# A change to a kernel

A Trainium2 kernel in raw Bass. Each change is traced through the code before it is run; then its result is given, and at the end why.

## The inputs

From the reference program:

~~~python
D_MODEL = 1024
BATCH = 1
SEQ = 1024
DEPTH = 1
CHUNK = 64
QUERY_BLOCK = 128
FOX_HEAD_DIM = 64
N_FOX_HEADS = (D_MODEL // 2) // FOX_HEAD_DIM
D_FOX = N_FOX_HEADS * FOX_HEAD_DIM
GDN_HEAD_DIM = 128
N_GDN_HEADS = (D_MODEL // 2) // GDN_HEAD_DIM
D_GDN = N_GDN_HEADS * GDN_HEAD_DIM
D_MIX = D_FOX + D_GDN
CONV_K = 4
D_FF = 4 * D_MODEL
EPS = 1e-6
PROJ_SIZES = (D_FOX, D_FOX, D_FOX, N_FOX_HEADS, D_GDN, D_GDN, D_GDN, N_GDN_HEADS, N_GDN_HEADS, D_GDN)
D_PROJ = sum(PROJ_SIZES)
kernel_name = "fox_gdn_hymba_sandwich_block"
_drawn_inputs = setup_inputs
def setup_inputs(seed: int = 0) -> dict:
    key = jax.random.key(seed)
    ks = jax.random.split(key, 16)
    f32 = jnp.float32
    def gain(k, n):
        return 1.0 + 0.1 * jax.random.normal(k, (n,), f32)
    x = jax.random.normal(ks[0], (BATCH, SEQ, D_MODEL), f32)
    pre_mix_norm = gain(ks[1], D_MODEL)
    w_in = jax.random.normal(ks[2], (D_MODEL, D_PROJ), f32) * D_MODEL ** -0.5
    fox_f_bias = 3.0 + 0.5 * jax.random.normal(ks[3], (N_FOX_HEADS,), f32)
    fox_out_norm = gain(ks[4], FOX_HEAD_DIM)
    gdn_conv_w = jax.random.normal(ks[5], (CONV_K, 3 * D_GDN), f32) * CONV_K ** -0.5
    gdn_a_log = jnp.log(jax.random.uniform(ks[6], (N_GDN_HEADS,), f32, 1.0, 16.0))
    dt = jnp.exp(jax.random.uniform(ks[7], (N_GDN_HEADS,), f32, np.log(1e-3), np.log(1e-1)))
    gdn_dt_bias = dt + jnp.log(-jnp.expm1(-dt))
    gdn_out_norm = gain(ks[8], GDN_HEAD_DIM)
    w_out = jax.random.normal(ks[9], (D_MIX, D_MODEL), f32) * D_MIX ** -0.5
    post_mix_norm = gain(ks[10], D_MODEL)
    pre_mlp_norm = gain(ks[11], D_MODEL)
    w_up = jax.random.normal(ks[12], (D_MODEL, D_FF), f32) * D_MODEL ** -0.5
    w_down = jax.random.normal(ks[13], (D_FF, D_MODEL), f32) * D_FF ** -0.5
    post_mlp_norm = gain(ks[14], D_MODEL)
    return {"x": x, "pre_mix_norm": pre_mix_norm, "w_in": w_in, "fox_f_bias": fox_f_bias,
            "fox_out_norm": fox_out_norm, "gdn_conv_w": gdn_conv_w, "gdn_a_log": gdn_a_log,
            "gdn_dt_bias": gdn_dt_bias, "gdn_out_norm": gdn_out_norm, "w_out": w_out,
            "post_mix_norm": post_mix_norm, "pre_mlp_norm": pre_mlp_norm, "w_up": w_up,
            "w_down": w_down, "post_mlp_norm": post_mlp_norm}
def setup_inputs(seed=0):
    import zlib
    import numpy as np
    out = dict(_drawn_inputs(seed))
    spreads = {}
    factors = {}
    for name, (base, spread) in spreads.items():
        noise = np.random.default_rng([zlib.crc32(name.encode()), seed]).standard_normal(out[name].shape)
        drawn = base * np.exp(spread * noise) if base else spread * noise
        out[name] = __import__('jax').numpy.asarray(drawn.astype(out[name].dtype))
    for name, factor in factors.items():
        out[name] = (out[name] * factor).astype(out[name].dtype)
    return out
~~~

## The kernel

This version passes the check below. Parts that the changes do not touch are left out, as marked.

~~~python
from contextlib import ExitStack
import itertools
import concourse.bass as bass
from concourse import mybir
F32 = mybir.dt.float32
F32R = mybir.dt.float32r
BF16 = mybir.dt.bfloat16
ALU = mybir.AluOpType
ACT = mybir.ActivationFunctionType
AX_X = mybir.AxisListType.X
P = 128
SEQ = 1024
D = 1024
KT = D // P
NT = SEQ // P
# ... lines 16 to 18 left out
CHUNK = 128
NCHUNK = SEQ // CHUNK
FOX_HEADS, FOX_DIM = 8, 64
GDN_HEADS, GDN_DIM = 4, 128
# ... lines 23 to 40 left out
PAIR_KINDS = [("FV", 0), ("GZ", 0), ("GQ", 0), ("FQ", 0), ("GK", 0), ("FK", 0), ("GV", 0),
# ... lines 42 to 50 left out
HT = NT // 2
IDENT, DECAY_MASK, LEVEL_MASK = 0, 1, 2
N_CONST = 2 + LEVELS
def numbered(names):
    return {name: n + 1 for n, name in enumerate(names)}
# ... lines 56 to 71 left out
    return what in ACT_READS or (what == "XR" and lev < LEVELS - 1)
FOX_TILES = [(h, hh, qb) for h in range(GDN_HEADS) for hh in range(2) for qb in range(NT)]
NFT = len(FOX_TILES)
# ... lines 75 to 81 left out
def at(engine, time, *item):
    PLAN[engine].append((time, item))
# ... lines 84 to 90 left out
        h, what, g, lev = name
        at("pe", t, "fill", name)
        if what in ("k", "q"):
# ... lines 94 to 105 left out
        if what in ("knT", "kbT", "qnT"):
# ... lines 107 to 110 left out
        if what in ("v", "z", "k", "q", "fv") and g == 1 and h + 1 < GDN_HEADS:
# ... lines 112 to 114 left out
def plan_scan(h):
    length = PHASE if h + 1 < GDN_HEADS else LAST_PHASE
    for c in range(NCHUNK):
        t = (h + 1) * PHASE + (c + 0.3) * length / NCHUNK
        last = h == GDN_HEADS - 1
# ... lines 120 to 131 left out
        if c % 4 == 3:
            tail = ("gdn", h, c // 4)
            at("dve", t + 4.0, "tail_mean", tail)
            at("pool", t + 4.1, "tail_power", tail)
            for k in range(4):
                at("dve", t + (6.0 + 0.4 * k if last else 8.0 + 2.0 * k), "tail_norm", "gdn", (h, c - 3 + k))
def fox_weight(i):
    return 1.6 + 0.27 * FOX_TILES[i][2]
def plan_fox():
    total, share = sum(fox_weight(i) for i in range(NFT)), 0.84
    starts, done = [], 0.0
    for i in range(NFT + 2):
        part = done / total
        starts.append(FOX_START + part / share * (GDN_HEADS * PHASE - FOX_START) if part < share
                      else GDN_HEADS * PHASE + (part - share) / (1 - share) * LAST_PHASE)
        done += fox_weight(i) if i < NFT else 2.5
    at("act", 0.0, "k_hi", 0)
    at("dve", 0.0, "k_lo", 0)
    for i in range(NFT):
        b, nxt, end = starts[i], starts[i + 1], starts[i + 2]
        nk = FOX_TILES[i][2] + 1
        n, qb = divmod(i, NT)
# ... lines 154 to 163 left out
        if qb >= 4:
            at("pe", u, "turn", i, 1)
            at("dve" if FOX_CHUNK[(i, 1)] % 2 else "act", u + 0.55, "copy", i, 1)
        at("pe", u + 0.01, "pv", i, 0)
        v = max(nxt + 0.92 * length, u + 1.7)
        if qb >= 4:
# ... lines 170 to 176 stand in the diff
        if qb == 2 and 1 <= n < 2 * GDN_HEADS - 1:
            at("sp", b, "load", "fox", n + 1)
        if qb % HT == HT - 1:
# ... lines 180 to 187 stand in the diff
plan_fox()
ORDER = {engine: [item for _, item in sorted(items, key=lambda x: x[0])] for engine, items in PLAN.items()}
def numbered_of(engine, *kinds):
    return numbered([item for item in ORDER[engine] if item[0] in kinds])
FILLS = [item[1] for item in ORDER["pe"] if item[0] == "fill"]
FILL = numbered(FILLS)
ACT_PREP = numbered_of("act", "square", "read", "gl", "decay")
DVE_PREP = numbered_of("dve", "mean", "scale", "kb", "read")
POOL_PREP = numbered_of("pool", "power", "decay", "kd", "kbg", "qd", "level", "R0")
TAILS = [item[1] for item in ORDER["pool"] if item[0] == "tail_power"]
TAIL = numbered(TAILS)
MEAN = numbered([item[1] for item in ORDER["dve"] if item[0] == "tail_mean"])
NORM_SUM = numbered_of("dve", "mean")
# ... lines 201 to 220 stand in the diff
    return (6, 7, 5, 4, 3) if f < IN_PRE else (1, 6, 7, 5, 2, 4, 3)
IN_SPLIT_ORDER, IN_UP_ORDER = list(IN_BEFORE), list(IN_BEFORE)
for _f in range(NPAIR):
    IN_SPLIT_ORDER += [(_f, i) for i in in_turns(_f)]
    IN_UP_ORDER += [(_f, i) for i in ((1, 6, 5, 7, 2, 4, 3) if _f == NPAIR - 1 else in_turns(_f))]
IN_UP, IN_SPLIT = numbered(IN_UP_ORDER), numbered(IN_SPLIT_ORDER)
# ... lines 227 to 234 left out
def in_splits_after(f, i):
    if f + 1 == NPAIR:
        return ()
    count, target = IN_SPLIT[(0, 3)], 0
    for g in range(f + 1):
        for j in in_turns(g):
            count = max(count, target)
            target = IN_SPLIT[(g + 1, j)] if (g + 1, j) not in IN_BEFORE else 0
            if (g, j) == (f, i):
                return IN_SPLIT_ORDER[count:max(count, target)]
# ... lines 245 to 253 left out
def wide(ap, n):
    return ap.unsqueeze(2).to_broadcast([ap.shape[0], ap.shape[1], n])
def stacked(ap, n):
    return ap.unsqueeze(1).to_broadcast([ap.shape[0], n, ap.shape[1]])
def build(nc, x, pre_mix_norm, w_in, fox_f_bias, fox_out_norm, gdn_conv_w, gdn_a_log,
# ... lines 259 to 265 left out
    with ExitStack() as ctx:
        def sem(name):
            return ctx.enter_context(nc.semaphore(name))
        ps = ctx.enter_context(nc.psum_tensor("ps", [P, 8 * 512], F32))
        def banks(first, count=1):
            return ps[:, first * 512:(first + count) * 512]
        def placed(name, at, shape, dt=F32):
            return nc.alloc_sbuf_tensor_at(name, shape, dt, offset=at)
        HK = KT // 2
# ... lines 275 to 279 left out
        fox_norm_row = placed("fox_norm_row", 144320, [P, FOX_DIM])
# ... lines 281 to 311 left out
        i_bt_hi = {i: placed(f"i_bt_hi{i}", at, [P, HK, HALF], F32R) for i, at in I_BT_AT.items()}
        i_bt_lo = {i: placed(f"i_bt_lo{i}", at + 8192, [P, HK, HALF], F32R) for i, at in I_BT_AT.items()}
# ... lines 314 to 317 left out
        i_ring_hi = {r: placed(f"i_ring_hi_{r}", at, [P, HK, P], F32R) for r, at in I_RING_AT.items()}
        i_ring_lo = {r: placed(f"i_ring_lo_{r}", at + 2048, [P, HK, P], F32R) for r, at in I_RING_AT.items()}
# ... lines 320 to 329 left out
        v_tok = [placed(f"v_tok{s}", 32896 - 4096 * s, [P, NT, P]) for s in range(2)]
# ... lines 331 to 339 left out
        k_first = placed("k_first", 159680, [P, SEQ], F32R)
        k_split = [placed(f"k_split{s}", 110720 + 4096 * s, [P, SEQ], F32R) for s in range(2)]
        cum_row = [placed(f"cum_row{s}", at, [P, SEQ]) for s, at in enumerate((123008, 118912))]
        probs = [placed(f"probs{s}", 127104 + 4096 * s, [P, SEQ]) for s in range(2)]
        probs_t = [placed(f"probs_t{s}", 135296 + 2048 * s, [P, 4, P]) for s in range(2)]
        q_hi = [placed(f"q_hi{s}", 139392 + 512 * s, [P, P], F32R) for s in range(2)]
# ... lines 346 to 352 stand in the diff
        sums = placed("sums", 146944, [P, 2, 4])
        means = placed("means", 146880, [P, 2, 4])
        powers = placed("powers", 146912, [P, 2, 4])
        row_min = placed("row_min", SMALL + 64, [P, 2])
        row_sum = placed("row_sum", SMALL + 128, [P, 2, NT])
        fox_ss = placed("fox_ss", SMALL + 192, [P, 2, NT])
        fox_rr = placed("fox_rr", SMALL + 256, [P, 2, NT])
        fox_ms = placed("fox_ms", SMALL + 320, [P, 2, NT])
# ... lines 361 to 379 left out
        r_inv = placed("r_inv", 221120, [P, 2, 4, P])
        xb = placed("xb", 225216, [P, 2, 4, P])
        gate_ps = banks(6, 2)
        turned_ps = banks(4)
        fills = [banks(1), banks(2), banks(3)]
        scan_ps, late_scan, fox_s = banks(0), banks(1), banks(4, 2)
# ... lines 386 to 392 stand in the diff
            return bank(f).rearrange("p (t d) -> p t d", t=4)
        def turned_gates(row):
            return turned_ps.rearrange("p (t r) -> p t r", r=P)[:, :, row:row + GDN_HEADS].rearrange("p t h -> p h t")
        def side(f, s):
            return (o_top if s == 0 else o_bot)[f % 2]
# ... lines 398 to 405 left out
        def mixed_fox(half, h):
            return mixed_half[half][:, :, h * P:(h + 1) * P]
        def mixed_gdn(half, h):
            return mixed_half[half][:, :, D_FOX + h * P:D_FOX + (h + 1) * P]
# ... lines 410 to 476 left out
        q_ready = sem("q_ready")
        fox_scored = sem("fox_scored")
        fox_max = sem("fox_max")
        fox_exp = sem("fox_exp")
        fox_turned = sem("fox_turned")
# ... lines 482 to 488 stand in the diff
        tail_mean = sem("tail_mean")
        tail_power = sem("tail_power")
        z_normed = sem("z_normed")
        mixed_ready = sem("mixed_ready")
        w_out_hi = sem("w_out_hi")
# ... lines 494 to 501 left out
        I_BT = numbered([(5, 0), (3, 0), (5, 1), (3, 1), (6, 0), (7, 0), (6, 1), (7, 1), (4, 2)])
# ... lines 503 to 514 left out
        POST = numbered(POST_ORDER)
        def x_banks(t):
            return banks(6 if t % 2 == 0 else 2, 2)
        def i_bank(f, which):
            return banks(4 * (f % 2) + "abcd".index(which))
# ... lines 520 to 547 left out
        def heads_over(eng):
            eng.wait_ge(mixed_ready, len(NORMS))
# ... lines 550 to 658 left out
        UP, SPLIT = numbered(UP_ORDER), numbered(SPLIT_ORDER)
# ... lines 660 to 668 left out
        def splits_after(f, i):
            if f + 1 == FP:
                return ()
            count, target = SPLIT[(0, 3)], 0
            for g in range(f + 1):
                for j in up_turns(g):
                    count = max(count, target)
# ... lines 676 to 715 left out
        NSTEP = len(PASSES) * FP
# ... lines 717 to 746 left out
        def _(sp):
# ... lines 748 to 816 left out
            def load_kk(n):
                h, hh = divmod(n, 2)
# ... lines 819 to 823 left out
            def load_q2(n):
                h, hh = divmod(n, 2)
# ... lines 826 to 1014 left out
        def _(act):
# ... lines 1016 to 1073 left out
            def tap0(f, s):
# ... lines 1075 to 1086 left out
                nc.scalar.activation(conv_y[s][:, :], side(f, s)[:, 0:SEQ], ACT.Copy, scale=conv_tap(f, s, 0)).then_inc(tap0_done, 1)
            def post(f, s):
                kind, _ = PAIR_KINDS[f]
# ... lines 1090 to 1098 left out
                else:
                    nc.scalar.activation(tile, tile, ACT.Copy, scale=FOX_DIM ** -0.5).then_inc(post_done, 1)
            for t in range(NT):
# ... lines 1102 to 1104 left out
                nc.scalar.activation(x_sq[:, :], x_in[t % 6][:, :], ACT.Square, accum_out=x_ss[:, t:t + 1]).then_inc(x_square, 1)
# ... lines 1106 to 1109 left out
                if t == 5:
                    act.wait_ge(gate_w_loaded, 48)
                    nc.scalar.activation(gate_w_hi[:, :, :], gate_w[:, :, :], ACT.Copy).then_inc(gate_w_hi_ready, 1)
# ... lines 1113 to 1153 left out
            def gates_out(half):
                act.wait_ge(gate_turned, 2 + half)
                act.wait_ge(gates_copied, 2 * half + 2)
                for kind, row in ((G_EXP, ROW_G), (G_REST, ROW_REST)):
                    nc.scalar.activation(gates_all[:, kind, :, half * HT:(half + 1) * HT], turned_gates(row), ACT.Exp).then_inc(gates_exp, 1)
            def k_hi(n):
# ... lines 1160 to 1164 left out
                nc.scalar.activation(k_parts(n)[:, :], kk_raw[:, :], ACT.Copy).then_inc(k_hi_ready, 1)
            def g_last_out(p):
# ... lines 1167 to 1169 left out
                last = decay[:, :, :].rearrange("p t d -> p (t d)")[:, CHUNK - 1::CHUNK]
                nc.scalar.activation(g_last[p % 2][:, :], last, ACT.Exp).then_inc(act_prep, 1)
# ... lines 1172 to 1176 left out
            def square(name):
                p, what, g, _ = name
# ... lines 1179 to 1184 left out
                nc.scalar.activation((kn if what == "k" else qn)[:, :, :], bank4(FILL[name] - 1), ACT.Square).then_inc(act_prep, 1)
            def read(name):
                p, what, g, _ = name
                s, four = p % 2, slice(4 * g, 4 * g + 4)
                if what == "mask":
                    act.wait_ge(filled, FILL[name])
                    for i, tile in enumerate(level_masks(g)):
                        done = nc.scalar.activation(tile, bank4(FILL[name] - 1)[:, i, :], ACT.Copy)
                    done.then_inc(act_prep, 1)
                    return
                dst = {"fv": v_tok[s][:, four, :], "z": z_tok[s][:, four, :], "knT": knT[:, :, :], "qnT": qnT[:, :, :], "kbT": kbT[:, :, :],
# ... lines 1196 to 1199 left out
                if what == "z" and g == 0 and p >= 2:
                    act.wait_ge(mixed_ready, NORM[("gdn", (p - 2, NT - 1))])
                if what == "fv" and g == 0 and p >= 2:
                    act.wait_ge(fox_pv, last_chunk(16 * (p - 1) - 1) + 1)
                nc.scalar.activation(dst, bank4(FILL[name] - 1), ACT.Copy).then_inc(act_prep, 1)
            def p_chunk(i, c):
# ... lines 1206 to 1210 left out
                nc.scalar.activation(probs_t[0][:, 0:nb, :], fox_t(n)[:, 0:nb * P].rearrange("p (t d) -> p t d", t=nb), ACT.Copy).then_inc(pt_act, 1)
            def queries(i):
                n, qb = i // NT, i % NT
                if qb == 0:
# ... lines 1215 to 1219 left out
                nc.scalar.activation(q_hi[i % 2][:, :], q2[n % 2][:, qb * P:(qb + 1) * P], ACT.Copy).then_inc(q_hi_ready, 1)
            def fox_exps(i):
                nk = (FOX_TILES[i][2] + 1) * P
                n, qb = divmod(i, NT)
                act.wait_ge(fox_max, i + 1)
                if n >= 2 and qb % HT == 0:
                    act.wait_ge(tail_mean, MEAN[("fox", n - 2, qb // HT)])
                nc.scalar.activation(probs[i % 2][:, 0:nk], probs[i % 2][:, 0:nk], ACT.Exp, bias=row_min[:, i % 2:i % 2 + 1], scale=-1.0,
# ... lines 1228 to 1243 stand in the diff
                    act.wait_ge(late_out, LATE_OUT[(h, c)])
                    src = late_scan[:, 0:P]
                else:
                    act.wait_ge(state_ready, h * NCHUNK + c + 1)
                    src = scan_ps[:, 2 * P:3 * P]
                nc.scalar.activation(mixed_gdn(c // HT, h)[:, c % HT, :], src, ACT.Copy).then_inc(o_read, 1)
            def gdn_square(h, c):
                n = h * NCHUNK + c
                act.wait_ge(o_read, n + 1)
                if h >= 1 and c % HT == 0:
                    act.wait_ge(tail_mean, MEAN[("gdn", h - 1, c // HT)])
                if n >= 1:
                    act.wait_ge(gdn_square_done, n)
                nc.scalar.activation(sq_gdn[:, :], mixed_gdn(c // HT, h)[:, c % HT, :], ACT.Square,
                                     accum_out=gdn_ss[:, c:c + 1]).then_inc(gdn_square_done, 1)
            def w_hi_part(c):
# ... lines 1260 to 1263 left out
                nc.scalar.activation(big_hi[:, :, c * P:(c + 1) * P], w_out_raw[c % 7][:, :, :], ACT.Copy).then_inc(w_out_hi, 1)
            heads = iter(ORDER["act"])
            def take(count):
                for item in itertools.islice(heads, count):
                    kind, n = item[:2]
# ... lines 1269 to 1323 left out
            def m_hi_part(t):
# ... lines 1325 to 1327 left out
                nc.scalar.activation(m_hi[t % 2][:, :, :], mixed_banks(t).rearrange("p (k m) -> p k m", k=KT), ACT.Copy).then_inc(m_hi_ready, 1)
            def out_square(t):
# ... lines 1330 to 1332 left out
                nc.scalar.activation(y_buf[t % 2][:, :], out_banks(t), ACT.Square, accum_out=o_ss[:, t:t + 1]).then_inc(o_square, 1)
            def x_new_square(t):
                act.wait_ge(x_new_ready, t + 1)
                nc.scalar.activation(y_buf[t % 2][:, :], x_t[t % 2][:, :], ACT.Square, accum_out=o_ss[:, NT + t:NT + t + 1]).then_inc(o_square, 1)
            def h2_out(t):
                act.wait_ge(h2_turned, t + 1)
                if t < HT:
                    cols = slice(t * P, (t + 1) * P)
                    turned = banks(6, 2).rearrange("p (k m) -> p k m", k=KT)
                    nc.scalar.activation(ba_hi[:, :, cols], turned, ACT.Copy).then_inc(h2_hi_ready, 1)
                    nc.scalar.activation(h_raw[:, :, cols], turned, ACT.Copy).then_inc(h2_raw_ready, 1)
                else:
                    cols = slice((t - HT) * P, (t - HT + 1) * P)
                    nc.scalar.activation(h_b22[:, :, cols], banks(7).rearrange("p (k m) -> p k m", k=HK), ACT.Copy).then_inc(h2_raw_ready, 1)
            def up_hi(f, i):
# ... lines 1348 to 1364 left out
                nc.scalar.activation(ring_hi[r][:, :, :], up_weights(f, i), ACT.Copy).then_inc(u_hi_ready, 1)
            def bt_hi_part(i, part):
# ... lines 1367 to 1378 left out
                nc.scalar.activation(bt_hi[i][:, :, cols], bt_raw[i][:, :, cols], ACT.Copy).then_inc(bt_hi_ready, 1)
# ... lines 1380 to 1523 left out
        def _(dve):
# ... lines 1525 to 1589 left out
            def gates(n):
# ... lines 1591 to 1595 left out
                elif n == 1:
                    nc.vector.scalar_tensor_tensor(out=gate_y[g_rows, :], in0=gate_y[g_rows, :], scalar=0.0, in1=gate_u[g_rows, :],
                                                   op0=ALU.max, op1=ALU.add).then_inc(gate_dve, 1)
                elif n == 2:
                    dve.wait_ge(gate_dve, 2)
                    nc.vector.tensor_scalar(gate_y[g_rows, :], gate_y[g_rows, :], row_a[g_rows, 1:2], -1.0, ALU.mult, ALU.mult).then_inc(gate_dve, 1)
                elif n == 3:
                    dve.wait_ge(gate_dve, 3)
                    dve.wait_ge(keep_loaded, 16)
                    nc.vector.tensor_tensor_scan(gate_rows[:, :], keep[:, :], gate_y[:, :], 0.0, ALU.mult, ALU.add).then_inc(gate_dve, 1)
# ... lines 1606 to 1611 left out
            def gates_out(half):
                dve.wait_ge(gate_turned, 2 + half)
                cols = slice(half * HT, (half + 1) * HT)
                nc.vector.tensor_copy(gates_all[:, BETA, :, cols], turned_gates(ROW_BETA)).then_inc(gates_copied, 1)
                nc.vector.tensor_scalar(gates_all[:, MINUS_G, :, cols], turned_gates(ROW_G), -1.0, None, ALU.mult).then_inc(gates_copied, 1)
            def c_out(f, i):
                after(dve, f, i)
                if i == 6:
# ... lines 1620 to 1622 left out
                    nc.vector.tensor_tensor(i_u2[:, :], i_bank(f, "b"), i_p1[f % 3][:, :], ALU.add).then_inc(i_step, 1)
                    return
                if i == 7:
                    dve.wait_ge(i_step, in_c(f, "u2"))
                    nc.vector.tensor_tensor(i_u3[:, :], i_bank(f, "c"), i_u2[:, :], ALU.add).then_inc(i_step, 1)
                    return
                if i == 5:
# ... lines 1630 to 1635 left out
                    nc.vector.tensor_tensor(o_bot[f % 2][:, tokens(1)], i_bank(f, "d"), i_u3[:, :], ALU.add).then_inc(i_step, 1)
                elif i == 4:
                    nc.vector.tensor_tensor(o_bot[f % 2][:, tokens(0)], i_bank(f, "c"), i_u2[:, :], ALU.add).then_inc(i_step, 1)
                elif i == 3:
                    nc.vector.tensor_tensor(o_top[f % 2][:, tokens(1)], i_bank(f, "d"), i_u2[:, :], ALU.add).then_inc(i_step, 1)
            def conv(f, a, b):
                for op in range(a, b):
# ... lines 1643 to 1648 left out
                    nc.vector.scalar_tensor_tensor(out=dst, in0=side(f, s)[:, n * HALF + tap:(n + 1) * HALF + tap], scalar=conv_tap(f, s, tap),
                                                   in1=dst, op0=ALU.mult, op1=ALU.add).then_inc(conv_step, 1)
# ... lines 1651 to 1654 left out
            def norm_mean(name):
                p, what, g, _ = name
                which, tile = (0, kn) if what == "k" else (1, qn)
                dve.wait_ge(act_prep, ACT_PREP[("square", name)])
                nc.vector.tensor_reduce(sums[:, which, :], tile[:, :, :], AX_X, ALU.add).then_inc(norm_sum, 1)
                dve.wait_ge(norm_sum, NORM_SUM[("mean", name)])
                nc.vector.tensor_scalar(means[:, which, :], sums[:, which, :], EPS, None, ALU.add).then_inc(dve_prep, 1)
            def norm_scale(name):
                p, what, g, _ = name
                which, tile = (0, kn) if what == "k" else (1, qn)
                dve.wait_ge(pool_prep, POOL_PREP[("power", name)])
                nc.vector.scalar_tensor_tensor(out=tile[:, :, :], in0=bank4(FILL[name] - 1), scalar=1.0 if what == "k" else GDN_DIM ** -0.5,
                                               in1=wide(powers[:, which, :], P), op0=ALU.mult, op1=ALU.mult).then_inc(dve_prep, 1)
            def k_beta(name):
                p, _, g, _ = name
# ... lines 1670 to 1674 left out
                nc.vector.tensor_tensor(kbg[:, g, :, :], kn[:, :, :], wide(gates_all[:, BETA, p, 4 * g:4 * g + 4], P), ALU.mult).then_inc(dve_prep, 1)
            def read(name):
# ... lines 1677 to 1680 left out
                if what == "v":
                    if p == 0 and g == 0:
                        after(dve, NPAIR - 1, 4)
                    nc.vector.tensor_tensor(vb[:, g, :, :], src, wide(gates_all[:, BETA, p, four], P), ALU.mult).then_inc(dve_prep, 1)
                elif what == "X":
                    if p == 0:
                        dve.wait_ge(act_prep, ACT_PREP[("read", (0, "mask", 1, 0))])
                    nc.vector.tensor_tensor(xb[:, g, :, :], src, stacked(level_mask(lev), 4), ALU.mult).then_inc(dve_prep, 1)
                elif what in ("N", "A"):
# ... lines 1690 to 1694 left out
                    nc.vector.tensor_tensor(dst, src, decay[:, four, :], ALU.mult).then_inc(dve_prep, 1)
                elif what == "M0":
                    nc.vector.tensor_tensor(t_inv[:, g, :, :], stacked(ident, 4), src, ALU.subtract).then_inc(dve_prep, 1)
# ... lines 1698 to 1703 left out
            def p_chunk(i, c):
# ... lines 1705 to 1709 left out
                nc.vector.tensor_copy(probs_t[1][:, 0:nb, :], fox_t(n)[:, 0:nb * P].rearrange("p (t d) -> p t d", t=nb)).then_inc(pt_dve, 1)
            def fox_scores(i):
# ... lines 1712 to 1717 left out
                nc.vector.tensor_tensor_reduce(out=probs[i % 2][:, 0:nk], in0=fox_s[:, 0:nk], in1=cum_row[n % 2][:, 0:nk], scale=-1.0,
                                               scalar=-LOWEST, op0=ALU.add, op1=ALU.min,
                                               accum_out=row_min[:, i % 2:i % 2 + 1]).then_inc(fox_max, 1)
# ... lines 1721 to 1723 left out
            def scan_state(h, c):
# ... lines 1725 to 1731 left out
                nc.vector.scalar_tensor_tensor(out=state[:, :], in0=state[:, :], scalar=g_last[h % 2][:, c:c + 1],
                                               in1=scan_ps[:, P:2 * P], op0=ALU.mult, op1=ALU.add).then_inc(state_ready, 1)
            def mean(tail):
                what, n, half = tail
                cols = slice(half * HT, (half + 1) * HT)
                if what == "gdn":
                    dve.wait_ge(gdn_square_done, n * NCHUNK + (half + 1) * HT)
# ... lines 1739 to 1755 stand in the diff
                o = mixed_gdn(c // HT, h)[:, c % HT, :]
                nc.vector.scalar_tensor_tensor(out=o, in0=o, scalar=gdn_ms[:, c:c + 1], in1=z_tok[h % 2][:, c, :],
                                               op0=ALU.mult, op1=ALU.mult).then_inc(mixed_ready, 1)
            heads = iter(ORDER["dve"])
            def take(count):
                for item in itertools.islice(heads, count):
                    kind, n = item[:2]
# ... lines 1763 to 1766 left out
                    elif kind == "kb":
# ... lines 1768 to 1772 left out
                    elif kind == "copy":
                        p_chunk(n, item[2])
                    elif kind == "k_lo":
                        k_lo(n)
                    elif kind == "v_new":
                        scan_v_new(n, item[2])
                    elif kind == "state":
                        scan_state(n, item[2])
                    elif kind == "tail_mean":
                        mean(n)
                    elif n == "fox":
                        fox_norm(*item[2])
                    else:
                        gdn_norm(*item[2])
# ... lines 1787 to 1832 left out
            def out_mean(t, second):
                col = NT * second + t
                dve.wait_ge(o_square, 2 * t + 1 + second)
                nc.vector.tensor_scalar(o_ms[:, col:col + 1], o_ss[:, col:col + 1], 1.0 / D, EPS, ALU.mult, ALU.add).then_inc(o_mean, 1)
            def out_norm(t):
# ... lines 1838 to 1840 left out
                nc.vector.scalar_tensor_tensor(out=y_buf[t % 2][:, :], in0=out_banks(t), scalar=o_rs[:, t:t + 1], in1=post_mix_row[:, :],
                                               op0=ALU.mult, op1=ALU.mult).then_inc(y_done, 1)
            def x_new_add(t):
                dve.wait_ge(row_loaded[t % 2], 16 * (GDN_HEADS + t // 2 + 1))
                dve.wait_ge(y_done, t + 1)
                nc.vector.tensor_tensor(x_t[t % 2][:, :], x_t[t % 2][:, :], y_buf[t % 2][:, :], ALU.add).then_inc(x_new_ready, 1)
            def h2_norm(t):
                dve.wait_ge(o_power, 2 * t + 2)
                nc.vector.scalar_tensor_tensor(out=y_buf[t % 2][:, :], in0=x_t[t % 2][:, :], scalar=o_rs[:, NT + t:NT + t + 1], in1=pre_mlp_row[:, :],
                                               op0=ALU.mult, op1=ALU.mult).then_inc(h2_normed, 1)
# ... lines 1851 to 1854 left out
            def bt_lo_part(i, part):
                cols = BT_COLS[part]
                dve.wait_ge(bt_hi_ready, BT[(i, part)])
# ... lines 1858 to 1895 left out
            def psum_add(f, what, bank, other, dst):
                nc.vector.tensor_tensor(dst, c_bank(f, bank), other, ALU.add).then_inc(c_step, 1)
            def relu_square(f, what, tile):
                dve.wait_ge(c_step, c_count(f, what) - 1)
                nc.vector.scalar_tensor_tensor(out=tile[:, :], in0=tile[:, :], scalar=0.0, in1=tile[:, :], op0=ALU.max, op1=ALU.mult).then_inc(c_step, 1)
# ... lines 1901 to 1995 left out
        def _(pool):
# ... lines 1997 to 2057 left out
            def k_decayed(name):
                p, _, g, _ = name
# ... lines 2060 to 2064 left out
            def k_beta_grown(name):
                p, _, g, _ = name
                pool.wait_ge(filled, FILL[name])
                nc.gpsimd.tensor_tensor(kbg[:, g, :, :], kbg[:, g, :, :], wide(gates_all[:, G_EXP, p, 4 * g:4 * g + 4], P), ALU.mult).then_inc(pool_prep, 1)
            def q_grown(name):
                p, _, g, _ = name
# ... lines 2071 to 2080 left out
            def queries(i):
                n, qb = i // NT, i % NT
# ... lines 2083 to 2087 left out
            def power(tail):
                what, n, half = tail
# ... lines 2090 to 2219 left out
        def _(pe):
            def turn_x(t):
# ... lines 2222 to 2224 left out
                for k in range(KT):
                    last = nc.tensor.transpose(x_banks(t)[:, k * P:(k + 1) * P], x_n[t % 2][:, k * P:(k + 1) * P], ident)
                last.then_inc(x_turned, 1)
            def in_up(f, i):
# ... lines 2229 to 2259 left out
                for k in range(HK):
                    nc.tensor.matmul(acc, i_ring_hi[r][:, k, :], b_hi[:, k, :], start=(first and k == 0), stop=False, skip_group_check=True)
                    nc.tensor.matmul(acc, i_ring_hi[r][:, k, :], b_lo[:, k, :], start=False, stop=False, skip_group_check=True)
                    last = nc.tensor.matmul(acc, i_ring_lo[r][:, k, :], b_hi[:, k, :], start=False, stop=(k == HK - 1), skip_group_check=True)
                last.then_inc(i_done, 1)
            def gate_products(half, terms):
                acc = gate_ps[:, half * HALF:(half + 1) * HALF]
                for n, (first_k, b_hi, b_lo) in enumerate(terms):
                    if half == 1 and n >= 1:
                        pe.wait_ge(x_bt_lo, I_BT[(5 if n == 1 else 3, 1)])
                    for k in range(HK):
# ... lines 2271 to 2273 left out
                        last = nc.tensor.matmul(acc, w_lo, b_hi[:, k, :], start=False, stop=(n == len(terms) - 1 and k == HK - 1))
                last.then_inc(gate_done, 1)
            def turn_gates(half):
# ... lines 2277 to 2283 left out
                for t in range(HT):
                    cols = slice((half * HT + t) * P, (half * HT + t + 1) * P)
                    last = nc.tensor.transpose(turned_ps[:, t * P:(t + 1) * P], gate_rows[:, cols], ident)
                last.then_inc(gate_turned, 1)
# ... lines 2288 to 2302 left out
            def four_products(f, lhs, rhs):
                for i in range(4):
                    last = nc.tensor.matmul(bank(f)[:, i * P:(i + 1) * P], lhs(i), rhs(i), start=True, stop=True)
                last.then_inc(filled, 1)
            def four_turned(f, src):
                for i in range(4):
                    last = nc.tensor.transpose(bank(f)[:, i * P:(i + 1) * P], src(i), ident)
                last.then_inc(filled, 1)
            def prep(name):
# ... lines 2312 to 2326 left out
                if what == "mask":
                    for i, tile in enumerate(level_masks(g)):
                        last = nc.tensor.transpose(bank(f)[:, i * P:(i + 1) * P], tile, ident)
                    last.then_inc(filled, 1)
# ... lines 2331 to 2385 left out
            def fills_read():
                for name in FILLS[-NFILL_BANKS:]:
                    wait_read(pe, name)
            def scores(i):
                n, qb = i // NT, i % NT
                pe.wait_ge(q_ready, i + 1)
                if qb == 0:
# ... lines 2393 to 2399 left out
                nk = (qb + 1) * P
# ... lines 2401 to 2404 left out
                nc.tensor.matmul(fox_s[:, qb * P:nk], ident_bf[:, :], causal_bf[:, :], start=False, stop=True,
# ... lines 2406 to 2408 left out
            def turn(i, c):
# ... lines 2410 to 2412 left out
                if TURN_BEFORE[n] is not None:
                    wait_copied(TURN_BEFORE[n])
                if n == LATE_TURNS[0]:
                    fills_read()
                for kb in range(4 * c, min(4 * c + 4, FOX_TILES[i][2] + 1)):
                    last = nc.tensor.transpose(fox_t(n)[:, (kb - 4 * c) * P:(kb - 4 * c + 1) * P], probs[i % 2][:, kb * P:(kb + 1) * P], ident)
                last.then_inc(fox_turned, 1)
            def times_v(i, c):
# ... lines 2421 to 2434 stand in the diff
                s, n = h % 2, h * NCHUNK + c
                pe.wait_ge(state_ready, h * NCHUNK + c)
                if (h, c - 1) not in LATE_OUT:
                    pe.wait_ge(o_read, n)
                if c == 1:
# ... lines 2440 to 2444 left out
            def scan_second(h, c):
# ... lines 2446 to 2457 left out
                if late and c == 0:
                    fills_read()
# ... lines 2460 to 2468 left out
            def take(count):
                for item in itertools.islice(heads, count):
                    kind, n = item[:2]
# ... lines 2472 to 2475 left out
                    elif kind == "turn":
                        turn(n, item[2])
                    elif kind == "pv":
                        times_v(n, item[2])
                    elif kind == "scan_v":
                        scan_first(n, item[2])
                    else:
                        scan_second(n, item[2])
# ... lines 2484 to 2496 left out
            pe.wait_ge(w_out_lo, KT)
            def turn_mixed(t):
                pe.wait_ge(mixed_ready, norms_of(t))
                if t == 0:
                    pe.wait_ge(fox_max, NFT)
# ... lines 2502 to 2508 stand in the diff
                    last = nc.tensor.transpose(mixed_banks(t)[:, k * P:(k + 1) * P], mixed_tile(t)[:, k * P:(k + 1) * P], ident)
                last.then_inc(m_turned, 1)
            def turn_h2(t):
                pe.wait_ge(h2_normed, t + 1)
                if t >= 1:
                    pe.wait_ge(h2_lo_ready, t)
                for k in range(KT):
                    last = nc.tensor.transpose(banks(6, 2)[:, k * P:(k + 1) * P], y_buf[t % 2][:, k * P:(k + 1) * P], ident)
                last.then_inc(h2_turned, 1)
            turn_mixed(0)
            for t in range(NT):
# ... lines 2520 to 2524 left out
                for n in range(2):
                    acc = banks(2 * (t % 2) + n)
                    cols = slice(n * HALF, (n + 1) * HALF)
                    for k in range(KT):
                        nc.tensor.matmul(acc, m_hi[t % 2][:, k, :], big_hi[:, k, cols], start=(k == 0), stop=False)
                        nc.tensor.matmul(acc, m_hi[t % 2][:, k, :], big_lo[:, k, cols], start=False, stop=False)
                        last = nc.tensor.matmul(acc, m_lo[t % 2][:, k, :], big_hi[:, k, cols], start=False, stop=(k == KT - 1))
                last.then_inc(out_done, 1)
                if t >= 1:
                    turn_h2(t - 1)
            def up(f, i):
# ... lines 2536 to 2538 left out
                acc = banks((0, 4, 5)[f]) if (f, i) in BEFORE else c_bank(f, acc)
# ... lines 2540 to 2574 left out
                for k in range(HK):
                    nc.tensor.matmul(acc, ring_hi[r][:, k, :], b_hi[:, k, :], start=(first and k == 0), stop=False, skip_group_check=True)
                    nc.tensor.matmul(acc, ring_hi[r][:, k, :], b_lo[:, k, :], start=False, stop=False, skip_group_check=True)
                    last = nc.tensor.matmul(acc, ring_lo[r][:, k, :], b_hi[:, k, :], start=False, stop=(k == HK - 1), skip_group_check=True)
                last.then_inc(up_done, 1)
# ... lines 2580 to 2605 left out
            for n in range(NSTEP - LAST):
                p, kf = divmod(n, FP)
                pe.wait_ge(d_lo_ready, 2 * n + 2)
                for m in range(HT):
                    if kf == 0:
                        banks_ready(p, m)
                    last = d_product(n, m, kf == 0 and p in (0, 3), kf == FP - 1)
                    if n == FP - 1 and m < HT - 1:
                        last.then_inc(p1_tile_done, 1)
                last.then_inc(d_done, 1)
            for m in range(HT):
                for n in range(NSTEP - LAST, NSTEP):
                    if m == 0:
                        pe.wait_ge(d_lo_ready, 2 * n + 2)
                    last = d_product(n, m, False, n == NSTEP - 1)
                last.then_inc(d_tile_done, 1)
# ... lines 2622 to 2659 left out
~~~

## The check

Each version is built for the chip and then run in the instruction-level simulator with its race detector on. The run must end, and the outputs must be finite and agree with the reference within bounds. A version can fail by a data race, a semaphore race, a deadlock, NaN or inf, wrong values, a read of memory that it has not written, or a refusal by the build. The simulator fills memory that was never written with NaN and refuses most reads of bytes that still belong to an earlier tile.

## Change 1, to the kernel above

~~~diff
--- before.py
+++ after.py
@@ -170,7 +170,8 @@
             at("pe", v, "pv", i, 1)
         else:
             v = u
-        at("act", v + 0.7, "out", i)
+        if qb % HT == HT - 1:
+            at("act", v + 0.7, "out", i)
         if qb == 4 and n + 1 < 2 * GDN_HEADS:
             at("act", b + 0.5, "k_hi", n + 1)
             at("dve", b + 1.8, "k_lo", n + 1)
@@ -180,8 +181,7 @@
             tail = ("fox", n, qb // HT)
             at("dve", v + 1.9, "tail_mean", tail)
             at("pool", v + 2.0, "tail_power", tail)
-            for k in range(HT):
-                at("dve", v + (3.6 + 0.3 * k if i == NFT - 1 else 5.0 + 1.5 * k), "tail_norm", "fox", (n, qb - HT + 1 + k))
+            at("dve", v + (3.6 if i == NFT - 1 else 6.0), "tail_norm", "fox", (n, qb // HT))
 for _p in range(GDN_HEADS):
     plan_prep(_p)
     plan_scan(_p)
@@ -201,20 +201,17 @@
 FOX_RR = numbered([tail for tail in MEAN if tail[0] == "fox"])
 NORMS = [item[1:] for item in ORDER["dve"] if item[0] == "tail_norm"]
 NORM = numbered(NORMS)
+FOX_NORM = numbered([norm for norm in NORMS if norm[0] == "fox"])
 _items = ORDER["pe"]
 _free = max(n for n, item in enumerate(_items) if item[0] == "fill")
 LATE_SCANS = [item[1:] for item in _items[_free:] if item[0] == "scan_o"]
 LATE_TURNS = [FOX_CHUNK[item[1:]] for item in _items[_free:] if item[0] == "turn"]
-LATE_TILES = [item[1] for item in _items[_free:] if item[0] == "pv" and item[2] == 0]
 LATE_OUT = numbered(LATE_SCANS)
 def turn_bank(n):
     return 3 if n in LATE_TURNS and n % 2 == 1 else 6
-def out_bank(i):
-    return 2 if i in LATE_TILES and i % 2 == 1 else 7
 TURN_BEFORE = {n: max((m for m in range(n) if turn_bank(m) == turn_bank(n)), default=None) for n in range(NFC)}
-OUT_BEFORE = {i: max((j for j in range(i) if out_bank(j) == out_bank(i)), default=None) for i in range(NFT)}
 def norms_of(t):
-    return max(count for (_, (_, tile)), count in NORM.items() if tile == t)
+    return max(count for (what, (_, part)), count in NORM.items() if part == (t if what == "gdn" else t // HT))
 IN_PRE = 2
 IN_BEFORE = [(0, 1), (1, 1), (0, 2), (1, 2)]
 def in_turns(f):
@@ -346,7 +343,6 @@
         q_lo = [placed(f"q_lo{s}", 140416 + 512 * s, [P, P], F32R) for s in range(2)]
         state = placed("state", 141440, [P, P])
         v_new = placed("v_new", 141952, [P, P])
-        sq_fox = placed("sq_fox", 142464, [P, FOX_DIM])
         sq_gdn = placed("sq_gdn", 142720, [P, P])
         SMALL = 143232
         g_last = [placed(f"g_last{s}", SMALL + 32 * s, [P, NCHUNK]) for s in range(2)]
@@ -386,7 +382,9 @@
         def fox_t(n):
             return banks(turn_bank(n))
         def fox_o(i):
-            return banks(out_bank(i))
+            return banks(7)[:, i % NT * FOX_DIM:(i % NT + 1) * FOX_DIM]
+        def fox_o4(n, half):
+            return banks(7)[:, half * HT * FOX_DIM:(half + 1) * HT * FOX_DIM].rearrange("p (t d) -> p t d", t=HT)
         def bank(f):
             return fills[f % NFILL_BANKS]
         def bank4(f):
@@ -482,7 +480,9 @@
         pt_act = sem("pt_act")
         pt_dve = sem("pt_dve")
         fox_pv = sem("fox_pv")
+        fox_copied = sem("fox_copied")
         fox_read = sem("fox_read")
+        fox_scaled = sem("fox_scaled")
         gdn_square_done = sem("gdn_square_done")
         rr_ready = sem("rr_ready")
         norm_sum = sem("norm_sum")
@@ -1228,16 +1228,16 @@
                                      accum_out=row_sum[:, n % 2, qb:qb + 1]).then_inc(fox_exp, 1)
             def fox_out(i):
                 h, hh, qb = FOX_TILES[i]
+                half = qb // HT
                 act.wait_ge(fox_pv, last_chunk(i) + 1)
-                if i == 0:
+                if i == HT - 1:
                     for s in range(2):
                         act.wait_ge(proj_stored[s], stores_of(NPAIR - 2 + s))
-                if i == HT:
+                if i == NT - 1:
                     act.wait_ge(filled, FILL[(0, "v", 1, 0)])
-                nc.scalar.activation(mixed_fox(qb // HT, h)[:, qb % HT, hh * FOX_DIM:(hh + 1) * FOX_DIM], fox_o(i)[:, 0:FOX_DIM], ACT.Copy)
-                if i >= 1:
-                    act.wait_ge(fox_read, i)
-                nc.scalar.activation(sq_fox[:, :], fox_o(i)[:, 0:FOX_DIM], ACT.Square, accum_out=fox_ss[:, hh, qb:qb + 1]).then_inc(fox_read, 1)
+                nc.scalar.activation(mixed_fox(half, h)[:, :, hh * FOX_DIM:(hh + 1) * FOX_DIM], fox_o4(i // NT, half), ACT.Copy).then_inc(fox_copied, 1)
+                act.wait_ge(fox_copied, i // HT + 1)
+                nc.scalar.activation(fox_o4(i // NT, half), fox_o4(i // NT, half), ACT.Square).then_inc(fox_read, 1)
             def o_out(h, c):
                 n = h * NCHUNK + c
                 if (h, c) in LATE_OUT:
@@ -1739,17 +1739,19 @@
                     nc.vector.tensor_scalar(gdn_ms[:, cols], gdn_ss[:, cols], GDN_DIM * EPS, None, ALU.add).then_inc(tail_mean, 1)
                     return
                 r, rr = row_sum[:, n % 2, cols], fox_rr[:, n % 2, cols]
-                dve.wait_ge(fox_read, n * NT + (half + 1) * HT)
+                dve.wait_ge(fox_read, 2 * n + half + 1)
+                nc.vector.tensor_reduce(fox_ss[:, n % 2, cols], fox_o4(n, half), AX_X, ALU.add).then_inc(rr_ready, 1)
                 nc.vector.scalar_tensor_tensor(out=rr, in0=r, scalar=FOX_DIM * EPS, in1=r, op0=ALU.mult, op1=ALU.mult).then_inc(rr_ready, 1)
-                dve.wait_ge(rr_ready, FOX_RR[tail])
+                dve.wait_ge(rr_ready, 2 * FOX_RR[tail])
                 nc.vector.tensor_tensor(fox_ms[:, n % 2, cols], fox_ss[:, n % 2, cols], rr, ALU.add).then_inc(tail_mean, 1)
-            def fox_norm(n, qb):
+            def fox_norm(n, half):
                 h, hh = divmod(n, 2)
-                dve.wait_ge(tail_power, TAIL[("fox", n, qb // HT)])
+                dve.wait_ge(tail_power, TAIL[("fox", n, half)])
                 dve.wait_ge(masks_ready, 4)
-                o = mixed_fox(qb // HT, h)[:, qb % HT, hh * FOX_DIM:(hh + 1) * FOX_DIM]
-                nc.vector.scalar_tensor_tensor(out=o, in0=o, scalar=fox_ms[:, n % 2, qb:qb + 1], in1=fox_norm_row[:, :],
-                                               op0=ALU.mult, op1=ALU.mult).then_inc(mixed_ready, 1)
+                o = mixed_fox(half, h)[:, :, hh * FOX_DIM:(hh + 1) * FOX_DIM]
+                nc.vector.tensor_tensor(o, o, wide(fox_ms[:, n % 2, half * HT:(half + 1) * HT], FOX_DIM), ALU.mult).then_inc(fox_scaled, 1)
+                dve.wait_ge(fox_scaled, FOX_NORM[("fox", (n, half))])
+                nc.vector.tensor_tensor(o, o, stacked(fox_norm_row[:, :], HT), ALU.mult).then_inc(mixed_ready, 1)
             def gdn_norm(h, c):
                 dve.wait_ge(tail_power, TAIL[("gdn", h, c // HT)])
                 dve.wait_ge(z_normed, h + 1)
@@ -2421,14 +2423,12 @@
                 n, (h, hh, qb) = FOX_CHUNK[(i, c)], FOX_TILES[i]
                 wait_copied(n)
                 if c == 0:
-                    if OUT_BEFORE[i] is not None:
-                        pe.wait_ge(fox_read, OUT_BEFORE[i] + 1)
-                    if i == LATE_TILES[0]:
-                        fills_read()
+                    if i >= HT and qb % HT == 0:
+                        pe.wait_ge(tail_mean, MEAN[("fox", (i - HT) // NT, 1 - qb // HT)])
                     if hh == 0 and qb == 0:
                         pe.wait_ge(act_prep, ACT_PREP[("read", (h, "fv", 1, 0))])
                 for kb in range(4 * c, min(4 * c + 4, qb + 1)):
-                    last = nc.tensor.matmul(fox_o(i)[:, 0:FOX_DIM], probs_t[n % 2][:, kb - 4 * c, :], v_tok[h % 2][:, kb, hh * FOX_DIM:(hh + 1) * FOX_DIM],
+                    last = nc.tensor.matmul(fox_o(i), probs_t[n % 2][:, kb - 4 * c, :], v_tok[h % 2][:, kb, hh * FOX_DIM:(hh + 1) * FOX_DIM],
                                             start=(kb == 0), stop=(kb == qb))
                 last.then_inc(fox_pv, 1)
             def scan_first(h, c):
@@ -2502,7 +2502,7 @@
                     pe.wait_ge(state_ready, GDN_HEADS * NCHUNK)
                     pe.wait_ge(o_read, GDN_HEADS * NCHUNK)
                 elif t == 1:
-                    pe.wait_ge(fox_read, NFT)
+                    pe.wait_ge(tail_mean, MEAN[("fox", 2 * GDN_HEADS - 1, 1)])
                 if t >= 2:
                     pe.wait_ge(m_lo_ready, t)
                 for k in range(KT):
~~~

### Trace

1. The hunks in order.
 - `plan_fox`: ACT item "out" only for `qb % HT == HT - 1`. Four DVE "tail_norm" items per half become one, keyed `(n, half)`, at v+6.0 (v+3.6 for the last tile).
 - Tables: `FOX_NORM` added; `LATE_TILES`, `out_bank` and `OUT_BEFORE` removed; `norms_of` matches halves for fox.
 - `sq_fox` removed.
 - `fox_o(i)` becomes 64 columns of bank 7 at `i % 8 * 64`; `fox_o4` views four of them.
 - Semaphores `fox_copied` and `fox_scaled` added.
 - ACT `fox_out`: one Copy and one in-place PSUM Square per half.
 - DVE `mean`: an added reduce into `fox_ss`; `fox_norm` works on a half in two ops.
 - PE `times_v`: the wait on `fox_read` becomes a wait on `tail_mean`, and one `fills_read()` is dropped.
 - `turn_mixed(1)`: waits on `tail_mean`.

2. Plan and counts. "out" now runs for i = 3, 7, 11, ..., 63, which is 16 calls. `fox_copied` is waited at `i // HT + 1`: 1 at i=3, 2 at i=7, 16 at i=63, one increment per call. `fox_read` also rises by one per call. `mean` waits `2 * n + half + 1`: (0,0) gives 1, (0,1) gives 2, (7,1) gives 16. These agree.

3. Norm counts. A DVE item is `("tail_norm", "fox", (n, half))`. `item[1:]` is `("fox", (n, half))`, which is the key that `fox_norm` looks up in `FOX_NORM`. Dispatch passes `*item[2]`, so two arguments arrive. `mixed_ready` rises once per NORMS item, from the second op, and `heads_over` uses `len(NORMS)`. In `norms_of`, gdn entries match c == t and fox entries match half == t // 4. Tile 5 therefore waits for the fox half-1 norms of all eight heads.

4. Does the shared bank break accumulation? `start=(kb == 0)` clears written-bits across bank 7, but not data, by the Trainium skill's PSUM page. For qb=3, kb=0 starts and kb=1..3 add onto columns 192..255, whose bits its own first matmul set. For qb=7, `pv 0` runs kb=0..3 and `pv 1` runs kb=4..7 with no start. A start of tile i+1 between them would make kb=4 overwrite. In the old code ordinary tiles shared bank 7, and tile i+1 waited `fox_read` of tile i, which needs the last chunk of i; the reverse order would have stuck. Late tiles alternated banks 7 and 2, so that argument does not cover them. There `act.wait_ge(fox_pv, last_chunk(i) + 1)` counts chunks, which fits only if chunks are issued tile by tile. The planned time of `pv 1` is `max(nxt + 0.92 * length, u + 1.7)`; the lines giving u and length are left out. The printed count supports the serial order.

5. Bank 7 turnover. At i=4 the PE waits MEAN of ("fox", (4-4)//8=0, 1-1=0). At i=8 it is (0,1), at i=12 (1,0), at i=60 (7,0). So every half is consumed before the PE writes into the bank again. Within a half the PE writes all four tiles while no other engine touches those results. The `tail_mean` increment is on the `tensor_tensor` that follows `dve.wait_ge(rr_ready, 2 * FOX_RR[tail])`, which counts the reduce from PSUM. ACT and DVE accesses are ordered by `fox_read`. No bank collision is left. Tile 0 has no predecessor wait in either version.

6. ACT pair. The Copy reads [128, 4, 64] from PSUM and writes the same shape to `mixed_fox`; the Square writes fp32 into the same PSUM columns, which ScalarE may do. Could the Square overwrite what the Copy still reads? `act.wait_ge(fox_copied, i // HT + 1)` holds it. The first write of half 0 is now at i=3, where the `proj_stored` waits moved. The first write of half 1 is at i=7, where the `filled` wait moved.

7. DVE `mean`. The reduce and the `rr` op each increment `rr_ready`, so two per tail; tail 1 waits 2 and tail 16 waits 32. `fox_ss` is written here before it is read, in place of ACT's `accum_out`, with the same sum of squares. The reduce has one PSUM input. Its overwrite of head n-2's column comes after that head's `tensor_tensor` incremented, and `fox_rr` is reused likewise; later DVE waits on `tail_power` and `fox_scaled` in `fox_norm` pass between them.

8. DVE `fox_norm`. `wide` takes [128,4] to [128,4,64]; `stacked` takes [128,64] to [128,4,64]. Both match `o`. The second op reads the first op's output, and `dve.wait_ge(fox_scaled, ...)` covers that same-engine hazard. The copied `o` is reached through `fox_copied`, `fox_read`, `tail_mean` and `tail_power`. The multiplication is unchanged in value, apart from rounding.

9. Removed `fills_read()`. Bank 2 no longer hosts late tiles. The odd late turns still use bank 3 after `if n == LATE_TURNS[0]: fills_read()`, so bank 2 is also drained before the output product uses banks 2 and 3.

10. `turn_mixed(1)`. MEAN of ("fox", 7, 1) is the last fox tail. It follows the DVE read of bank 7 and, through `fox_read`, the final `fox_pv`, so the transposed banks are free.

11. Can the new PE wait deadlock? `pv` of the next half sits on PE at its u+0.01, while "tail_mean" sits on DVE at v+1.9. For qb=3, v = u, so the next tile must be 1.9 later for the plan to run forward. For qb=7 the following tile is the short qb=0 one, so `pv` may be listed slightly before the tail. A cycle then needs DVE work before the tail, or ACT work before its "out", that depends on a PE item after that `pv`, inside a narrow window. ACT "out" at v+0.7 waits on earlier PE work only. PHASE, LAST_PHASE, FOX_START and u are in lines left out, so the margin cannot be counted. No printed item forms such a cycle.

12. Weighing. Counts, shapes, moved waits and PSUM rules hold. The riskiest access is the next half's start matmul in bank 7 beside the squares being reduced; `pe.wait_ge(tail_mean, ...)` closes it. The remaining doubt is a cycle between PE and DVE order. The forecast is a pass.

Verdict before the run: it passes the check (chance of passing: 79 in 100).

### Result

The version passed the check. It also gave the right result on a Trainium2 chip.

## Why change 1 passed

A near version failed with a data race:

~~~text
PsumBankConflict: PSUM bank conflict (core 0): PE WRITE(ps) and the earlier DVE READ(ps) both use PSUM bank 7, partitions 0-31, and nothing orders them: the earlier instruction is DVE instruction #335 and engine PE is only synchronized with DVE instructions through #334.
Prior Instruction I-4796 : DVE TensorReduce wait:S[fox_read]>=1 out=[dt.float32@fox_ss_179_set:[[16, 128], [1, 4]]] in=[dt.float32@ps_set+3584:[[4096, 128], [64, 4], [1, 64]]] op=AluOpType.add axis=AxisListType.X  update:S[rr_ready]++1
[cut]
~~~

From that version to this one:

~~~diff
--- before.py
+++ after.py
@@ -2424,6 +2424,6 @@
                 wait_copied(n)
                 if c == 0:
-                    if i >= NT and qb % HT == 0:
-                        pe.wait_ge(tail_mean, MEAN[("fox", i // NT - 1, qb // HT)])
+                    if i >= HT and qb % HT == 0:
+                        pe.wait_ge(tail_mean, MEAN[("fox", (i - HT) // NT, 1 - qb // HT)])
                     if hh == 0 and qb == 0:
                         pe.wait_ge(act_prep, ACT_PREP[("read", (h, "fv", 1, 0))])
~~~

Packing eight query tiles into bank 7, four to a half, makes three engines take turns there: PE writes, ACT copies and squares in place, and DVE now sums with `tensor_reduce(fox_ss[:, n % 2, cols], fox_o4(n, half), ...)`. The easiest break is PE starting the next half while that DVE reduce still reads. Its columns differ, but the Trainium skill's PSUM page says two engines on one bank and quadrant collide even at disjoint columns.

The line that holds it is `pe.wait_ge(tail_mean, MEAN[("fox", (i - HT) // NT, 1 - qb // HT)])`, run at every `i >= HT` with `qb % HT == 0`: i=4 waits for (0,0), i=8 for (0,1), i=12 for (1,0). `tail_mean` reaches the count waited for only after the `rr_ready` wait that covers the reduce.

The near version waited for the same half of the previous head, and only from `i >= NT`, so i=4 had no such wait. The message names the reduce with `fox_read` >= 1 reading at element 3584, which is 7 * 512: bank 7, half 0. PE is synchronized only through DVE #334, while the reduce is #335. The PE write is likely the first matmul of tile 4; the printed message does not name it. Before the change only ACT read a tile's output in PSUM, and `pe.wait_ge(fox_read, OUT_BEFORE[i] + 1)` covered it.

The trace in hindsight. The forecast was right. Step 5 decided it: it recounted the wait at i=4, 8, 12 and 60 and tied `tail_mean` to the reduce through `rr_ready`. Steps 6 to 8 closed the new same-engine hazards with `fox_copied`, `rr_ready` and `fox_scaled`. One sentence of step 11 is false, without effect on the verdict: ACT "out" does not wait on earlier PE work only, since `fox_out` also waits on `proj_stored` at i=3, as step 6 says, and on ACT's own `fox_copied`. Step 4 took the serial order of chunks from the `last_chunk` count, since the timing lines are left out. Step 11 could not count the schedule margin for the same reason; the run settles that no deadlock occurs, and the correct result on the chip agrees.

To carry over. When outputs that had separate turns in a PSUM bank are packed into one bank and a new engine reads them, check that the next writer waits for the last reader of the group just before it, even where the columns are disjoint.
